# A change to a kernel

A Trainium2 kernel in Tile. Each change is traced through the code before it is run; then its result is given, and at the end why.

## The inputs

From the reference program:

~~~python
D_MODEL = 1024
BATCH = 1
SEQ = 1024
DEPTH = 2
CHUNK = 64
RMS_EPS = 1e-6
M_HEADS = 4
M_HEAD_DIM = D_MODEL // 4
M_WIDTH = M_HEADS * M_HEAD_DIM
CONV_K = 4
P_GROUPS = 4
P_WINDOWS = (2, 4, 8, 16)
P_GROUP_DIM = D_MODEL // 4
P_WIDTH = P_GROUPS * P_GROUP_DIM
A_IN = 3 * M_WIDTH + 2 * M_HEADS + 2 * P_WIDTH
A_OUT_IN = M_WIDTH + P_WIDTH
C_HEADS = 8
QK_NOPE = 128
QK_ROPE = 64
QK_HEAD = QK_NOPE + QK_ROPE
V_HEAD = 128
Q_LORA = 384
KV_LORA = 256
C_WIDTH = C_HEADS * V_HEAD
C_IN = Q_LORA + KV_LORA + QK_ROPE + C_WIDTH
ROPE_THETA = 10000.0
Q_BLOCK = 128
N_A = (DEPTH + 1) // 2
N_C = DEPTH // 2
kernel_name = 'hybrid_mlstm_pool_mla_stream'
_drawn_inputs = setup_inputs
def setup_inputs(seed: int = 0) -> dict:
    key = jax.random.key(seed)
    ks = list(jax.random.split(key, 32))
    f32 = jnp.float32
    def normal(shape, scale):
        return jax.random.normal(ks.pop(), shape, f32) * scale
    def gain(shape):
        return 1.0 + normal(shape, 0.02)
    x = normal((BATCH, SEQ, D_MODEL), 1.0)
    offsets = jax.random.randint(ks.pop(), (BATCH, 1), 0, 64) * CHUNK
    positions = (offsets + jnp.arange(SEQ)[None, :]).astype(jnp.int32)
    a_b_if = jnp.concatenate([normal((N_A, M_HEADS), 0.1),
                              jnp.linspace(3.0, 6.0, M_HEADS)[None, :] + normal((N_A, M_HEADS), 0.1)], axis=-1)
    return {
        'x': x,
        'positions': positions,
        'a_norm_g': gain((N_A, D_MODEL)),
        'a_w_in': normal((N_A, D_MODEL, A_IN), D_MODEL ** -0.5),
        'a_b_if': a_b_if,
        'a_conv_w': normal((N_A, CONV_K, M_WIDTH), CONV_K ** -0.5),
        'a_conv_b': normal((N_A, M_WIDTH), 0.02),
        'a_w_q': normal((N_A, M_HEADS, M_HEAD_DIM, M_HEAD_DIM), M_HEAD_DIM ** -0.5),
        'a_w_k': normal((N_A, M_HEADS, M_HEAD_DIM, M_HEAD_DIM), M_HEAD_DIM ** -0.5),
        'a_w_v': normal((N_A, M_HEADS, M_HEAD_DIM, M_HEAD_DIM), M_HEAD_DIM ** -0.5),
        'a_head_norm_g': gain((N_A, M_WIDTH)),
        'a_skip': gain((N_A, M_WIDTH)),
        'a_pool_w': normal((N_A, P_GROUPS, P_GROUP_DIM, P_GROUP_DIM), P_GROUP_DIM ** -0.5),
        'a_pool_scale': 1.0 + normal((N_A, P_WIDTH), 0.1),
        'a_w_out': normal((N_A, A_OUT_IN, D_MODEL), A_OUT_IN ** -0.5),
        'c_norm_g': gain((N_C, D_MODEL)),
        'c_w_in': normal((N_C, D_MODEL, C_IN), D_MODEL ** -0.5),
        'c_q_norm_g': gain((N_C, Q_LORA)),
        'c_kv_norm_g': gain((N_C, KV_LORA)),
        'c_w_uq': normal((N_C, Q_LORA, C_HEADS * QK_HEAD), Q_LORA ** -0.5),
        'c_w_ukv': normal((N_C, KV_LORA, C_HEADS * (QK_NOPE + V_HEAD)), KV_LORA ** -0.5),
        'c_qn_g': gain((N_C, QK_HEAD)),
        'c_kn_g': gain((N_C, QK_HEAD)),
        'c_w_out': normal((N_C, C_WIDTH, D_MODEL), C_WIDTH ** -0.5),
    }
def setup_inputs(seed=0):
    import zlib
    import numpy as np
    out = dict(_drawn_inputs(seed))
    spreads = {}
    factors = {'a_norm_g': 3.109,
     'a_conv_b': 4.9,
     'a_head_norm_g': 8.0,
     'a_skip': 8.0,
     'c_norm_g': 8.0,
     'c_q_norm_g': 8.0,
     'c_kv_norm_g': 8.0,
     'c_qn_g': 8.0,
     'c_kn_g': 8.0}
    for name, (base, spread) in spreads.items():
        noise = np.random.default_rng([zlib.crc32(name.encode()), seed]).standard_normal(out[name].shape)
        drawn = base * np.exp(spread * noise) if base else spread * noise
        out[name] = __import__('jax').numpy.asarray(drawn.astype(out[name].dtype))
    for name, factor in factors.items():
        out[name] = (out[name] * factor).astype(out[name].dtype)
    return out
~~~

## The kernel

This version passes the check below. Parts that the changes do not touch are left out, as marked.

~~~python
import numpy as np
from contextlib import ExitStack
import concourse.bacc as bacc
import concourse.bass as bass
import concourse.tile as tile
from concourse import mybir
from concourse.bass_utils import run_bass_kernel_spmd
from concourse.masks import make_identity
F32 = mybir.dt.float32
F32R = mybir.dt.float32r
I32 = mybir.dt.int32
AF = mybir.ActivationFunctionType
ALU = mybir.AluOpType
PSUM = bass.MemoryType.PSUM
DRAM = bass.MemoryType.DRAM
AX = mybir.AxisListType
P = 128
S = 1024
D = 1024
NT = S // P
KD = D // P
HALF = 512
EPS = 1e-6
M_HEADS = 4
HD = 256
# ... lines 26 to 28 left out
ROPE = 64
QKH = NOPE + ROPE
QL = 384
KVL = 256
QL_T = QL // P
KVL_T = KVL // P
A_XM, A_OM, A_GATE, A_ZM, A_XP, A_ZP = 0, 1024, 2048, 2056, 3080, 4104
C_CQ, C_CKV, C_KPE, C_Z = 0, QL, QL + KVL, QL + KVL + ROPE
# ... lines 37 to 41 left out
OUT_AHEAD = 3
PAD = 15
TRI = (0, 512, 896, 1152, 1280)
# ... lines 45 to 52 left out
    for _ in range(n):
# ... lines 54 to 64 left out
def hybrid(tc, ins, consts, out, dbg=None):
    nc = tc.nc
    ctx = ExitStack()
    with ctx:
        _hybrid(ctx, tc, nc, ins, consts, out, dbg)
def _hybrid(ctx, tc, nc, ins, consts, out, dbg):
    V, A, G, T, SY = nc.vector, nc.scalar, nc.gpsimd, nc.tensor, nc.sync
    x_in = ins["x"][0]
    out_d = out[0]
    def pool(name, bufs=1, **kw):
        return tc.tile_pool(name=name, bufs=bufs, reuse_waits="tile", **kw)
    cp = ctx.enter_context(tc.tile_pool(name="const", bufs=1))
    dp = ctx.enter_context(tc.tile_pool(name="dram", bufs=1, space=DRAM))
    pmm = ctx.enter_context(tc.tile_pool(name="pmm", bufs=5, space=PSUM))
    ptr = ctx.enter_context(tc.tile_pool(name="ptr", bufs=3, space=PSUM))
    y_d = dp.tile([2 * D, S], F32, name="y_d")
# ... lines 81 to 92 stand in the diff
    def add_rows(name, ap, n):
        nonlocal at
        pieces.append((at, n, ap))
        col[name] = at
        at += n
    add_rows("conv_w", ins["a_conv_w"][0].rearrange("c (k p) -> (c k) p", p=P), 32)
    add_rows("conv_b", ins["a_conv_b"].rearrange("o (k p) -> (o k) p", p=P), 8)
    add_rows("head_g", ins["a_head_norm_g"].rearrange("o (k p) -> (o k) p", p=P), 8)
    add_rows("skip", ins["a_skip"].rearrange("o (k p) -> (o k) p", p=P), 8)
    add_rows("pool_s", ins["a_pool_scale"].rearrange("o (k p) -> (o k) p", p=P), 8)
    add_rows("c_norm_g", ins["c_norm_g"].rearrange("o (k p) -> (o k) p", p=P), 8)
    add_rows("q_norm_g", ins["c_q_norm_g"].rearrange("o (k p) -> (o k) p", p=P), QL_T)
    add_rows("kv_norm_g", ins["c_kv_norm_g"].rearrange("o (k p) -> (o k) p", p=P), KVL_T)
    add_rows("qn_g", ins["c_qn_g"][:, 0:NOPE], 1)
# ... lines 107 to 119 left out
    def split(hi, lo, src, hi_eng="pool"):
        if hi_eng == "pool":
            i = G.tensor_scalar(hi, src, 1.0, 1.0, ALU.mult, ALU.mult)
        elif hi_eng == "act":
            i = A.copy(hi, src)
        else:
            i = V.tensor_copy(hi, src)
        return i, V.tensor_tensor(lo, src, hi.bitcast(F32), ALU.subtract)
    def split_scaled(hi, lo, src, scale):
        A.activation(hi, src, AF.Copy if isinstance(scale, float) else AF.Identity, scale=scale)
        V.scalar_tensor_tensor(lo, src, scale, hi.bitcast(F32), ALU.mult, ALU.subtract)
    def split_psum(hi, lo, src):
        A.copy(hi, src)
        V.tensor_tensor(lo, src, hi.bitcast(F32), ALU.subtract)
    def mm3(acc, terms, start=True, stop=True):
        n = len(terms)
        for i, ((lh, ll), (rh, rl)) in enumerate(terms):
            T.matmul(acc, lh, rh, start=start and i == 0, stop=False)
            T.matmul(acc, lh, rl, start=False, stop=False)
            T.matmul(acc, ll, rh, start=False, stop=stop and i == n - 1)
    wpool = {}
    def wload(shape, src, hi_eng="pool", own=None, into=None):
        n = int(np.prod(shape[1:]))
        queue = wpool.get("queue", SY)
        wp, WN, nst, nsp = wpool["now"] if own is None else own
        sp_, nst = wpool.get("stage", (wp, nst)) if own is None else (wp, nst)
        st = sp_.tile([P, WN], F32, name="w_st", tag="w_st", bufs=nst)
        if into is not None:
            flat = "p k n -> p (k n)"
            queue.dma_start(st[:, :n].rearrange("p (k n) -> p k n", n=shape[2]), src)
            split(into[0][:].rearrange(flat), into[1][:].rearrange(flat), st[:, :n], hi_eng)
            return into
        hi = wp.tile([P, WN], F32R, name="w_hi", tag="w_hi", bufs=nsp)
        lo = wp.tile([P, WN], F32R, name="w_lo", tag="w_lo", bufs=nsp)
        if len(shape) == 3:
            sv = st[:, :n].rearrange("p (k n) -> p k n", n=shape[2])
            hv = hi[:, :n].rearrange("p (k n) -> p k n", n=shape[2])
            lv = lo[:, :n].rearrange("p (k n) -> p k n", n=shape[2])
        else:
            sv, hv, lv = st[:, :n], hi[:, :n], lo[:, :n]
        queue.dma_start(sv, src)
        insts = split(hi[:, :n], lo[:, :n], st[:, :n], hi_eng)
        if wpool.pop("behind", None):
            for i in insts:
                tc.keep_in_program_order(i)
        return hv, lv
    def rstd_of(dst, ssq, n):
        V.tensor_scalar(dst, ssq, 1.0 / n, EPS, ALU.mult, ALU.add)
        shape = list(dst.shape)
        G.tensor_tensor(dst, dst, mhalf[:shape[0], 0:1].to_broadcast(shape), ALU.pow)
    mhalf = cp.tile([P, 1], F32, name="mhalf")
    V.memset(mhalf[:], -0.5)
    w_in = ins["a_w_in"][0]
    wctx = ExitStack()
    wpool["now"] = (wctx.enter_context(pool("weights")), 4 * (HD + 8), 2, 3)
# ... lines 175 to 182 stand in the diff
    bs = hp.tile([P, NT, 4], F32, name="bs", bufs=1)
    wst = hp.tile([P, 4, 4], F32, name="wst", bufs=1)
    wint = hp.tile([P, 4, 4], F32, name="wint", bufs=1)
    pcorr = hp.tile([P, 4, 16], F32, name="pcorr", bufs=1)
    vones = hp.tile([P, 2], F32, name="vones", bufs=1)
    vzero = hp.tile([P, 2], F32, name="vzero", bufs=1)
    def om_weights(h, parts=(0, 1)):
        width = HD + (8 if h == M_HEADS - 1 else 0)
        c0 = A_OM + h * HD
        res = []
        for kk in parts:
            wh, wl = wload([P, 4, width], w_in[kk * 512:(kk + 1) * 512, c0:c0 + width].rearrange("(k p) n -> p k n", p=P))
            res += [(wh[:, k, :], wl[:, k, :]) for k in range(4)]
# ... lines 196 to 204 stand in the diff
    def new_sig():
        sig = hp.tile([P, NT, HD], F32, name="sig", tag="sig", bufs=1)
# ... lines 207 to 217 stand in the diff
            A.activation(sq[:], xts[j][:], AF.Square, accum_out=rs[:])
            rstd_of(rs[:], rs[:], D)
            return rs
        def x_scale(j, rs):
            V.scalar_tensor_tensor(xts[j][:], xts[j][:], rs[:], gbc[:], ALU.mult, ALU.mult)
# ... lines 223 to 232 stand in the diff
        V.memset(vones[:, 0:1], 1.0)
# ... lines 234 to 265 stand in the diff
        for _ in range(n):
            if next(gen, gen) is gen:
                return
    def y_store(row0, half, src):
        SY.dma_start(y_d[row0:row0 + P, half * HALF:(half + 1) * HALF], src)
    def xm_pieces(h, xm, ws=(None, None)):
        for f in range(2):
            x0 = xm[f]
            V.memset(x0[:, PAD - 3:PAD], 0.0)
            def use(half, ps):
# ... lines 276 to 285 stand in the diff
            A.activation(acc, xm[f][:, t0 + PAD:t0 + PAD + HALF], AF.Identity,
                         bias=gcol("conv_b", ft), scale=gcol("conv_w", 3 * 8 + ft))
            for tap in range(3):
                V.scalar_tensor_tensor(acc, xm[f][:, t0 + PAD - 3 + tap:t0 + PAD - 3 + tap + HALF], gcol("conv_w", tap * 8 + ft),
# ... lines 290 to 351 stand in the diff
            return t[0:p, at:at + n]
        def small(n=NT):
            return area(0, n * 4).rearrange("p (n h) -> p n h", h=4)
        a1, a2, a3, lf = small(), small(), small(), small()
        V.scalar_tensor_tensor(a1[:], f_v, -1.0, f_v, ALU.mult, ALU.max)
        A.activation(a1[:], a1[:], AF.Exp, scale=-1.0)
        V.tensor_scalar(a2[:], a1[:], 1.0, None, ALU.add)
        A.activation(a3[:], a2[:], AF.Ln)
        V.scalar_tensor_tensor(a1[:], a2[:], -1.0, a1[:], ALU.add, ALU.subtract)
        V.reciprocal(a2[:], a2[:])
        V.tensor_tensor(a1[:], a1[:], a2[:], ALU.mult)
        V.tensor_tensor(a3[:], a3[:], a1[:], ALU.subtract)
        V.scalar_tensor_tensor(lf[:], f_v, 0.0, a3[:], ALU.min, ALU.subtract)
# ... lines 365 to 370 left out
        ps = ptr.tile([P, 512], F32, name="g_ps", tag="tr")
# ... lines 372 to 410 left out
        for i in range(NT):
# ... lines 412 to 415 left out
            dst = rr[:, :, c, TRI[ii] // P:TRI[ii + 1] // P].rearrange("p h j -> p j h")
            V.tensor_tensor(dst, a1[:, 0:n, :], r[:, i:i + n, :], ALU.add)
        pq = ptr.tile([P, 512], F32, name="g_pq", tag="tr")
        T.transpose(pq[0:80, 0:P], rr[:].rearrange("p h c n -> p (h c n)"), ident[:])
        rrow = area(1, P, 80)
        V.tensor_copy(rrow[:], pq[0:80, 0:P])
        SY.dma_start(rr_d[:].rearrange("h c (n p) -> (h c n) p", p=P), rrow[:])
        for i in range(4):
            V.tensor_tensor(a1[:, i, :], base[:, 4, :], base[:, i, :], ALU.subtract)
            V.tensor_tensor(a2[:, i, :], base[:, 4 + i, :], base[:, 4, :], ALU.subtract)
        V.tensor_tensor(a1[:, 0:4, :], a1[:, 0:4, :], bs[:, 0:4, :], ALU.add)
        mb = carry[:, 4, :].unsqueeze(1).broadcast_to([P, 4, 4])
        V.tensor_tensor(a1[:, 0:4, :], a1[:, 0:4, :], mb, ALU.subtract)
        A.activation(wst[:], a1[:, 0:4, :], AF.Exp)
# ... lines 430 to 456 stand in the diff
            vl = hb.tile([P, 4, HD + 2], F32R, name="vl", tag="vl", bufs=1)
            V.tensor_copy(vh[:, :, HD:HD + 2], vones[:].unsqueeze(1).broadcast_to([P, 4, 2]))
            V.tensor_copy(vl[:, :, HD:HD + 2], vzero[:].unsqueeze(1).broadcast_to([P, 4, 2]))
            self.vh, self.vl = vh, vl
            for jj in range(2):
                ps = pmm.tile([P, 512], F32, name="v_ps", tag="mm")
                for j2 in range(2):
                    js = slice((2 * jj + j2) * P, (2 * jj + j2 + 1) * P)
                    mm3(ps[:, j2 * HD:(j2 + 1) * HD],
                        [((xh[:, k, js], xl[:, k, js]), (wv[0][:, k, :], wv[1][:, k, :])) for k in range(2)])
                pv = ps[:].rearrange("p (j d) -> p j d", d=HD)
                split_psum(vh[:, 2 * jj:2 * jj + 2, 0:HD], vl[:, 2 * jj:2 * jj + 2, 0:HD], pv)
                yield
        def q(self, ws):
# ... lines 471 to 473 left out
            for f in range(2):
                fs = slice(f * P, (f + 1) * P)
# ... lines 476 to 478 left out
        def decay(self):
            h, c, rb = self.h, self.c, self.rb
            for i in range(4):
                tr = slice(TRI[i], TRI[i + 1])
# ... lines 483 to 485 left out
        def scores(self):
            rb, kh, kl, qh, ql = self.rb, self.kh, self.kl, self.qh, self.ql
            self.sh = sh = hb.tile([P, TRI[4]], F32R, name="sh", tag="sh", bufs=1)
            self.sl = sl_ = hb.tile([P, TRI[4]], F32R, name="sl", tag="sl", bufs=1)
            for i in range(4):
                n = HALF - i * P
                ks = slice(i * P, (i + 1) * P)
                tr = slice(TRI[i], TRI[i + 1])
# ... lines 494 to 497 left out
        def update(self):
            h, xc, vh, vl = self.h, self.xc, self.vh, self.vl
# ... lines 500 to 511 left out
            for i in range(4):
                for f, acc in enumerate((acc0, acc1)):
                    fs = slice(f * P, (f + 1) * P)
# ... lines 515 to 518 left out
        def outputs(self, sig):
            h, c, sh, sl_, vh, vl, qh, ql = self.h, self.c, self.sh, self.sl, self.vh, self.vl, self.qh, self.ql
            self.hs = hs = hb.tile([P, 4, HD], F32, name="hs", tag="hs", bufs=1)
            ssq = hb.tile([P, 4], F32, name="h_ssq", tag="h_ssq", bufs=2)
            for j in range(4):
# ... lines 524 to 526 left out
                for i in range(j + 1):
                    o = TRI[i] + (j - i) * P
                    terms.append(((sh[:, o:o + P], sl_[:, o:o + P]), (vh[:, i, :], vl[:, i, :])))
                mm3(ps[:, 0:HD + 2], terms)
                num = ps
                if self.state is not None:
                    sth, stl = self.state
                    pi = ptr.tile([P, 512], F32, name="i_ps", tag="tr")
                    js = slice(j * P, (j + 1) * P)
                    mm3(pi[:, 0:HD + 2], [((qh[:, k, js], ql[:, k, js]), (sth[:, k, :], stl[:, k, :])) for k in range(2)])
                    num = hb.tile([P, HD + 2], F32, name="num", tag="num", bufs=1)
                    A.activation(num[:], pi[:, 0:HD + 2], AF.Copy, scale=wint[:, j, h:h + 1])
                    V.tensor_tensor(num[:], ps[:, 0:HD + 2], num[:], ALU.add)
                den = num[:, HD:HD + 1]
                dn = hb.tile([P, 1], F32, name="dn", tag="dn", bufs=4)
                V.scalar_tensor_tensor(dn[:], den, -1.0, emt[:, tj, h:h + 1], ALU.mult, ALU.max)
# ... lines 543 to 550 stand in the diff
            rstd_of(rs[:], ssq[:], HD)
            for j in range(4):
                V.tensor_scalar(hs[:, j, :], hs[:, j, :], rs[:, j:j + 1], None, ALU.mult)
        def turn(self, xc):
            h, hs = self.h, self.hs
            for f in range(2):
                pt = ptr.tile([P, 512], F32, name="hT_ps", tag="tr")
                for j in range(4):
                    T.transpose(pt[:, j * P:(j + 1) * P], hs[:, j, f * P:(f + 1) * P], ident[:])
                V.scalar_tensor_tensor(xc[:, f, :], pt[:], gcol("head_g", 2 * h + f), xc[:, f, :], ALU.mult, ALU.add)
    def skip_scale(h, xc):
        for f in range(2):
            A.activation(xc[:, f, :], xc[:, f, :], AF.Copy, scale=gcol("skip", 2 * h + f))
    def head_w(name, h):
        return wload([P, 2, HD], ins[name][0, h].rearrange("(k p) n -> p k n", p=P))
    def qk_weights(h, res):
        wt = []
        for name in ("a_w_q", "a_w_k"):
            wp, WN, nst, nsp = wpool["now"]
            st = wp.tile([P, WN], F32, name="w_st", tag="w_st", bufs=nst)
            sv = st[:, 0:2 * HD].rearrange("p (k n) -> p k n", n=HD)
            SY.dma_start(sv, ins[name][0, h].rearrange("(k p) n -> p k n", p=P))
            hi = wp.tile([P, WN], F32R, name="w_hi", tag="w_hi", bufs=nsp)
            lo = wp.tile([P, WN], F32R, name="w_lo", tag="w_lo", bufs=nsp)
            ps = ptr.tile([P, 512], F32, name="wT_ps", tag="tr")
            for d in range(2):
                for k in range(2):
                    T.transpose(ps[:, d * HD + k * P:d * HD + (k + 1) * P], sv[:, k, d * P:(d + 1) * P], ident[:])
            split_psum(hi[:, 0:2 * HD], lo[:, 0:2 * HD], ps[:])
            wt.append([t[:, 0:2 * HD].rearrange("p (k n) -> p k n", n=HD) for t in (hi, lo)])
        yield
        (qh, ql), (kh, kl) = wt
        ah = hb.tile([P, 2, HD], F32R, name="ah", tag="ah", bufs=1)
        al = hb.tile([P, 2, HD], F32R, name="al", tag="al", bufs=1)
        ps = pmm.tile([P, 512], F32, name="a_ps", tag="mm")
        for f in range(2):
            fs = slice(f * P, (f + 1) * P)
            mm3(ps[:, f * HD:(f + 1) * HD], [((qh[:, d, fs], ql[:, d, fs]), (kh[:, d, :], kl[:, d, :])) for d in range(2)])
# ... lines 589 to 636 stand in the diff
        c1.split_c(xc1)
        run(c1.v(x_1, wv))
# ... lines 639 to 670 stand in the diff
        kp = order[4 * (inner - 1) + c]
        return y_d[kp * 256:(kp + 1) * 256, (2 - row) * HALF:(3 - row) * HALF].rearrange("(k p) t -> p k t", p=P)
    def w_src(inner, colb, c):
        kp = order[4 * (inner - 1) + c]
        return w_out[kp * 256:(kp + 1) * 256, (colb - 1) * HALF:colb * HALF].rearrange("(k p) n -> p k n", p=P)
    def fetch(pl, tag, bufs, src, n=2 * HALF):
        st = pl.tile([P, n], F32, name="o_" + tag, tag=tag, bufs=bufs)
        tc.keep_in_program_order(SY.dma_start(st[:, 0:2 * HALF].rearrange("p (k n) -> p k n", n=HALF), src))
        return st[:, 0:2 * HALF]
    def pair(t):
        return t.rearrange("p (k n) -> p k n", n=HALF)
    def operand(pl, tags, bufs, src, n=2 * HALF):
        hi = pl.tile([P, n], F32R, name=tags[0], tag=tags[0], bufs=bufs)
        lo = pl.tile([P, n], F32R, name=tags[1], tag=tags[1], bufs=bufs)
# ... lines 685 to 688 left out
    def b_op(src):
        wp, WN, nst, nsp = wpool["now"]
        return operand(wp, ("w_hi", "w_lo"), nsp, src, WN)
    def early(src):
        wp, WN, nst, nsp = wpool["now"]
        return fetch(wp, "w_st", nst, src, WN)
    L, R = slice(0, HALF), slice(HALF, D)
    def banks(n):
        kinds = [(pmm, "mm")] * 4 if n % 2 == 0 else [(pmm, "mm")] + [(ptr, "tr")] * 3
        return [bank.tile([P, 512], F32, name="o_ps", tag=tag) for bank, tag in kinds]
    def chunk_mm(pss, ao, bo, c, js=range(4)):
        for j in js:
            sl = slice(j * P, (j + 1) * P)
            mm3(pss[j][:], [((ao[0][:, k, sl], ao[1][:, k, sl]), (bo[0][:, k, :], bo[1][:, k, :])) for k in range(2)],
# ... lines 703 to 719 stand in the diff
    tctx = ExitStack()
    tp_ = tctx.enter_context(pool("sums_b"))
    x1t = [op.tile([P, D], F32, name="x1t", tag="x1t", bufs=8) for _ in range(NT)]
    S1, S2, T1, T2 = {}, {}, {}, {}
    ST, TMP = 6, 3
    def stage(src):
        return fetch(sp, "st", ST, src)
    def tmp():
        return sp.tile([P, 2 * HALF], F32, name="o_tmp", tag="tmp", bufs=4)[:]
# ... lines 729 to 742 left out
    def sums(n, c):
        if (n, c) in ops:
            return
        if n == 1:
            a_, b_ = raw[n, c] = tmp(), tmp()
# ... lines 748 to 758 left out
        elif n == 4:
            a_, w21 = raw[n, c]
# ... lines 761 to 766 left out
    def evict(n, j, ps):
        r1, r2 = x1t[4 + j], x1t[j]
        if n == 0:
            A.copy(r1[:, L], ps)
        elif n == 1:
            A.copy(r2[:, L], ps)
        elif n == 2:
            A.copy(r2[:, R], ps)
        elif n == 3:
            tt(r1[:, R], ps, r1[:, L], ALU.add)
            tt(r2[:, L], r1[:, R], r2[:, L], ALU.add)
            tt(r1[:, R], r1[:, R], r2[:, R], ALU.add)
            tt(r2[:, R], r2[:, L], r2[:, R], ALU.add)
            G.dma_start(r2[:], x_in[j * P:(j + 1) * P, :], accum_op=ALU.add)
        elif n == 4:
            tt(r2[:, L], r2[:, L], ps, ALU.subtract)
            G.dma_start(r1[:], x_in[(4 + j) * P:(5 + j) * P, :], accum_op=ALU.add)
        elif n == 5:
            tt(r1[:, L], ps, r1[:, L], ALU.add)
        else:
            tt(r1[:, R], ps, r1[:, R], ALU.add)
    def norm_stats(tp, srcs):
        ssq = tp.tile([P, 4], F32, name="nt_ssq", tag="nt_ssq", bufs=4)
        for j, xt in enumerate(srcs):
# ... lines 791 to 795 left out
        for j, xt in enumerate(srcs):
# ... lines 797 to 802 left out
            ps = ptr.tile([P, 512], F32, name="nt_ps", tag="tr")
# ... lines 804 to 853 left out
    pl = banks(6)
# ... lines 855 to 863 left out
    CW = C_Z // 2
# ... lines 865 to 867 left out
    def u_weights(c0):
        ws = []
        for k0 in range(0, KD, 3):
            kn = min(3, KD - k0)
            wh, wl = wload([P, kn, CW], w_c[k0 * P:(k0 + kn) * P, c0:c0 + CW].rearrange("(k p) n -> p k n", p=P))
            ws += [(wh[:, k, :], wl[:, k, :]) for k in range(kn)]
        return ws
    def u_tiles(c0, ws, js):
        for j in js:
            sl = slice(j * P, (j + 1) * P)
            ps = pmm.tile([P, 512], F32, name="u_ps", tag="mm")
            mm3(ps[:, 0:CW], [((x1h[:, k, sl], x1l[:, k, sl]), ws[k]) for k in range(KD)])
            A.copy(u[:, j, c0:c0 + CW], ps[:, 0:CW])
    ws = u_weights(0)
    u_tiles(0, ws, range(0, 4))
    x1_turn(1)
    octx.close()
    lc = ctx.enter_context(pool("lc", side="right"))
    cqh = lc.tile([P, QL_T, S], F32R, name="cqh", tag="cqh", bufs=1)
# ... lines 887 to 892 stand in the diff
    cgq = lc.tile([P, NT, ROPE], F32, name="cgq")
    sgq = lc.tile([P, NT, ROPE], F32, name="sgq")
    RH = ROPE // 2
    def rope(rp, src, cg, sg, n, eng):
        shape = [P, n, ROPE]
        ra = rp.tile(shape, F32, name="rope_a", tag=f"rope_a{n}", bufs=1 if n == NT else 2)
        rb = rp.tile(shape, F32, name="rope_b", tag=f"rope_b{n}", bufs=1 if n == NT else 2)
        eng.tensor_tensor(ra[:], src, cg, ALU.mult)
        eng.tensor_tensor(rb[:], src, sg, ALU.mult)
        eng.tensor_tensor(ra[:, :, 0:RH], ra[:, :, 0:RH], rb[:, :, RH:ROPE], ALU.subtract)
        eng.tensor_tensor(ra[:, :, RH:ROPE], ra[:, :, RH:ROPE], rb[:, :, 0:RH], ALU.add)
        return ra
    def rope_tables(rp, cgk, sgk):
# ... lines 906 to 909 left out
        pp = ptr.tile([P, 512], F32, name="pos_ps", tag="tr")
# ... lines 911 to 937 left out
        for k, part in ((k2, unit[0]), (k1, big[3]), (k1, big[4]), (k2, unit[1]), (k1, big[5]), (k1, big[6]),
                        (k2, unit[2]), (k1, big[7]), (k2, unit[3]), (k1, big[8])):
# ... lines 940 to 961 left out
        for c0, n in ((C_CQ, QL), (C_CKV, KVL)):
# ... lines 963 to 973 left out
        for c0, n, gname, dh, dl in ((C_CQ, QL, "q_norm_g", cqh, cql), (C_CKV, KVL, "kv_norm_g", ckh, ckl)):
# ... lines 975 to 980 left out
        wh, wl = wload([P, KD, P], w_c[:, C_Z + h * P:C_Z + (h + 1) * P].rearrange("(k p) n -> p k n", p=P))
        for half in range(2):
# ... lines 983 to 991 left out
    ws = u_weights(CW)
# ... lines 993 to 1000 left out
        sq = cin.tile([P, ROPE], F32, name="kpe_sq", tag="kpe_sq", bufs=2)
# ... lines 1002 to 1011 left out
    for src, dst in ((krh, kroh), (krl, krol)):
        for half in range(2):
# ... lines 1014 to 1023 left out
        wh, wl = wload([P, KVL_T, 2 * P], w_ukv[:, h * 2 * P:(h + 1) * 2 * P].rearrange("(k p) n -> p k n", p=P), own=wkv_own)
        knh = kvp.tile([P, S], F32R, name="knh", tag="knh", bufs=2)
        knl = kvp.tile([P, S], F32R, name="knl", tag="knl", bufs=2)
        vh = kvp.tile([P, NT, P], F32R, name="vh2", tag="vh2", bufs=2)
        vl = kvp.tile([P, NT, P], F32R, name="vl2", tag="vl2", bufs=2)
        rkb = kvp.tile([P, S], F32, name="rkb", tag="rkb", bufs=1)
        res += [knh, knl, vh, vl, rkb]
        ssq = kvp.tile([P, NT], F32, name="k_ssq", tag="k_ssq", bufs=2)
# ... lines 1032 to 1051 left out
        for half in range(2):
# ... lines 1053 to 1058 left out
        ps = ptr.tile([P, 512], F32, name="rk_ps", tag="tr")
# ... lines 1060 to 1180 left out
        later, after = [], []
# ... lines 1182 to 1292 left out
def kernel(**inputs):
    nc = bacc.Bacc("TRN2", target_bir_lowering=False, num_devices=1)
    arrays, ins, consts = {}, {}, {}
# ... lines 1296 to 1298 left out
        ins[name] = nc.dram_tensor(f"in_{name}_dram", a.shape, mybir.dt.from_np(a.dtype), kind="ExternalInput").ap()
    for name, a in _consts().items():
        arrays[f"const_{name}_dram"] = a
        consts[name] = nc.dram_tensor(f"const_{name}_dram", a.shape, mybir.dt.from_np(a.dtype), kind="ExternalInput").ap()
# ... lines 1303 to 1307 left out
~~~

## The check

Each version is built for the chip and then run in the instruction-level simulator with its race detector on. The run must end, and the outputs must be finite and agree with the reference within bounds. A version can fail by a data race, a semaphore race, a deadlock, NaN or inf, wrong values, a read of memory that it has not written, or a refusal by the build. The simulator fills memory that was never written with NaN and refuses most reads of bytes that still belong to an earlier tile. Tile gives a tile its slot at its first write; tiles of one tag take their slots in the order in which the code first writes them, while other ready work may be reordered; a deadlock over slots is found when the kernel is built. The race detector takes semaphore waits and drains, with what follows from them, as order. Queue order serves between TensorE's matmuls and transposes, except in the row-tile case below; on another engine it does not order a compute instruction's write after an earlier compute instruction's read, whatever the distance. It also counts as data races, when nothing orders them, two engines on one PSUM bank and 32-partition quadrant, reads included; two matmuls from different row tiles of one tiling mode into one bank and quadrant; and two Pool instructions in which different Q7 cores both read or both write the same 16 partitions, the cores being counted from each operand's start partition. A wait on an engine's compute instruction covers its earlier compute instructions. Most reads of SBUF or PSUM bytes last written under another tensor's name are refused, padding included.

## Change 1, to the kernel above

~~~diff
--- before.py
+++ after.py
@@ -81,12 +81,11 @@
     x1_d = dp.tile([S, D], F32, name="x1_d")
     rr_d = dp.tile([M_HEADS, 2, TRI[4]], F32, name="rr_d")
     z_d = dp.tile([D, S], F32, name="z_d")
+    zs_d = dp.tile([D, S], F32, name="zs_d")
     oz_d = dp.tile([D, S], F32, name="oz_d")
     rk_d = dp.tile([C_HEADS, S], F32, name="rk_d")
     ident = cp.tile([P, P], F32, name="ident")
     make_identity(nc, ident)
-    identr = cp.tile([P, P], F32R, name="identr")
-    V.tensor_copy(identr[:], ident[:])
     col = {}
     at = 0
     pieces = []
@@ -175,8 +174,19 @@
     xctx = ExitStack()
     hp = xctx.enter_context(pool("heads"))
     xp_ = xctx.enter_context(pool("xnT"))
-    xnh = xp_.tile([P, KD, S], F32R, name="xnh")
-    xnl = xp_.tile([P, KD, S], F32R, name="xnl")
+    def block(pl, name):
+        return tuple(pl.tile([P, 4, HALF], F32R, name=name + part, bufs=1) for part in ("h", "l"))
+    XB = {(r, c): block(xp_, f"x{r}{c}") for r in range(2) for c in range(2)}
+    sctx_ = ExitStack()
+    xs_ = sctx_.enter_context(pool("xsums", side="right"))
+    XS = [block(xs_, f"xs{i}") for i in range(4)]
+    def x_half(half, k):
+        b = XB[half, k // 4]
+        return b[0][:, k % 4, :], b[1][:, k % 4, :]
+    def x_tile(j, k):
+        b, sl = XB[j // 4, k // 4], slice((j % 4) * P, (j % 4 + 1) * P)
+        return b[0][:, k % 4, sl], b[1][:, k % 4, sl]
+    ph = {}
     gt = hp.tile([P, NT, 8], F32, name="gt", bufs=1)
     bif = hp.tile([P, 8], F32, name="bif", bufs=1)
     emt = hp.tile([P, NT, 4], F32, name="emt", bufs=1)
@@ -196,9 +206,8 @@
         return res
     def om_tile(h, sig, ws, j):
         width = HD + (8 if h == M_HEADS - 1 else 0)
-        sl = slice(j * P, (j + 1) * P)
         ps = pmm.tile([P, 512], F32, name="om_ps", tag="mm")
-        mm3(ps[:, 0:width], [((xnh[:, k, sl], xnl[:, k, sl]), ws[k]) for k in range(KD)])
+        mm3(ps[:, 0:width], [(x_tile(j, k), ws[k]) for k in range(KD)])
         A.activation(sig[:, j, :], ps[:, 0:HD], AF.Sigmoid)
         if width > HD:
             V.tensor_tensor(gt[:, j, :], ps[:, HD:width], bif[:], ALU.add)
@@ -207,11 +216,11 @@
         return sig
     with pool("xload") as tp:
         gbc = tp.tile([P, D], F32, name="gbc", bufs=1)
-        xts = []
+        xts = {}
         def load_x(j):
-            xt = tp.tile([P, D], F32, name="x_t", tag="x_t", bufs=8)
+            xt = tp.tile([P, D], F32, name="x_t", tag="x_t", bufs=5)
             SY.dma_start(xt[:], x_in[j * P:(j + 1) * P, :])
-            xts.append(xt)
+            xts[j] = xt
         def x_stats(j):
             rs = tp.tile([P, 1], F32, name="x_rs", tag="x_rs", bufs=4)
             sq = tp.tile([P, D], F32, name="x_sq", tag="x_sq", bufs=1)
@@ -223,10 +232,10 @@
         load_x(0)
         SY.dma_start(gbc[:], ins["a_norm_g"].to_broadcast([P, D]))
         x_scale(0, x_stats(0))
-        load_x(1)
+        load_x(4)
         ws = om_weights(M_HEADS - 1, (0,))
         ws += om_weights(M_HEADS - 1, (1,))
-        for j in range(2, NT):
+        for j in (1, 5, 2):
             load_x(j)
         SY.dma_start(bif[:], ins["a_b_if"].to_broadcast([P, 8]))
         SY.dma_start(pcorr[:].rearrange("p g w -> p (g w)"), consts["pool_corr"].to_broadcast([P, 64]))
@@ -234,32 +243,48 @@
         V.memset(vones[:, 1:2], 0.0)
         V.memset(vzero[:], 0.0)
         sig3 = new_sig()
-        def x_turn(j):
-            xt = xts[j]
-            js = slice(j * P, (j + 1) * P)
-            for k0 in range(0, KD, 4):
-                ps = ptr.tile([P, 512], F32, name="nt_ps", tag="tr")
-                for k in range(4):
-                    T.transpose(ps[:, k * P:(k + 1) * P], xt[:, (k0 + k) * P:(k0 + k + 1) * P], ident[:])
-                split_psum(xnh[:, k0:k0 + 4, js], xnl[:, k0:k0 + 4, js], ps[:].rearrange("p (k t) -> p k t", t=P))
-        x_scale(1, x_stats(1))
-        for j in range(NT):
-            if j + 2 < NT:
-                x_scale(j + 2, x_stats(j + 2))
-            x_turn(j)
-            if j > 0:
-                om_tile(M_HEADS - 1, sig3, ws, j - 1)
-            if j == 5:
+        def x_turn(p):
+            ts_ = slice(p * P, (p + 1) * P)
+            v = {}
+            for r in range(2):
+                for c in range(2):
+                    bank, tag = (pmm, "mm") if r and c else (ptr, "tr")
+                    ps = bank.tile([P, 512], F32, name="nt_ps", tag=tag)
+                    for k in range(4):
+                        T.transpose(ps[:, k * P:(k + 1) * P], xts[p + 4 * r][:, (4 * c + k) * P:(4 * c + k + 1) * P], ident[:])
+                    v[r, c] = ps[:].rearrange("p (k t) -> p k t", t=P)
+                    split_psum(XB[r, c][0][:, :, ts_], XB[r, c][1][:, :, ts_], v[r, c])
+            tmp_ = [hp.tile([P, PAD + S], F32, name="xsum", tag="px", bufs=2) for _ in range(2)]
+            s_ = [t[:, i * HALF:(i + 1) * HALF].rearrange("p (k t) -> p k t", t=P) for t in tmp_ for i in range(2)]
+            A.copy(s_[0], v[0, 0])
+            V.tensor_tensor(s_[2], v[1, 0], s_[0], ALU.subtract)
+            V.tensor_tensor(s_[0], v[0, 1], s_[0], ALU.add)
+            V.tensor_tensor(s_[1], s_[0], v[1, 0], ALU.subtract)
+            V.tensor_tensor(s_[3], v[1, 1], s_[1], ALU.subtract)
+            for i in range(4):
+                split(XS[i][0][:, :, ts_], XS[i][1][:, :, ts_], s_[i], "act")
+        x_scale(4, x_stats(4))
+        for p in range(4):
+            for j in (p + 1, p + 5):
+                if p < 3:
+                    if j not in xts:
+                        load_x(j)
+                    x_scale(j, x_stats(j))
+            x_turn(p)
+            if p > 0:
+                for j in (p - 1, p + 3):
+                    om_tile(M_HEADS - 1, sig3, ws, j)
+            if p == 2:
                 load_columns(tp)
-        om_tile(M_HEADS - 1, sig3, ws, NT - 1)
+        for j in (3, 7):
+            om_tile(M_HEADS - 1, sig3, ws, j)
     def feat_w(c0):
         return wload([P, KD, P], w_in[:, c0:c0 + P].rearrange("(k p) n -> p k n", p=P))
     def feat_pieces(c0, use, w=None):
         wh, wl = w or feat_w(c0)
         for half in range(2):
-            sl = slice(half * HALF, (half + 1) * HALF)
             ps = pmm.tile([P, 512], F32, name="fp_ps", tag="mm")
-            mm3(ps[:], [((wh[:, k, :], wl[:, k, :]), (xnh[:, k, sl], xnl[:, k, sl])) for k in range(KD)])
+            mm3(ps[:], [((wh[:, k, :], wl[:, k, :]), x_half(half, k)) for k in range(KD)])
             use(half, ps)
             yield
     def run(gen, n=10 ** 6):
@@ -276,10 +301,10 @@
                 A.copy(x0[:, PAD + half * HALF:PAD + (half + 1) * HALF], ps[:])
             yield from feat_pieces(A_XM + h * HD + f * P, use, ws[f])
     def new_xm():
-        return [hp.tile([P, PAD + S], F32, name="xm", tag="px", bufs=3) for _ in range(2)]
+        return [hp.tile([P, PAD + S], F32, name="xm", tag="px", bufs=2) for _ in range(2)]
     def conv(h, c, xm):
         t0 = c * HALF
-        xc = hp.tile([P, 2, HALF], F32, name="xc", tag="xc", bufs=2)
+        xc = ph["now"].tile([P, 2, HALF], F32, name="xc", tag="xc", bufs=4)
         for f in range(2):
             ft = 2 * h + f
             acc = xc[:, f, :]
@@ -290,62 +315,116 @@
                                        acc, ALU.mult, ALU.add)
             A.activation(acc, acc, AF.Silu)
         return xc
-    def xp_pieces(g, x0s):
+    def seven(c0, loc, done):
+        pp = ph["now"]
+        wp, WN, nst, nsp = wpool["now"]
+        N = 4 * 2 * P
+        def raw(kk):
+            st = wp.tile([P, WN], F32, name="w_st", tag="w_st", bufs=nst)
+            v = st[:, 0:N].rearrange("p (k n) -> p k n", n=2 * P)
+            SY.dma_start(v, w_in[kk * 512:(kk + 1) * 512, c0:c0 + 2 * P].rearrange("(k p) n -> p k n", p=P))
+            return v
+        def operands(src, n=2 * P):
+            hi = wp.tile([P, WN], F32R, name="w_hi", tag="w_hi", bufs=nsp)
+            lo = wp.tile([P, WN], F32R, name="w_lo", tag="w_lo", bufs=nsp)
+            hv, lv = (t[:, 0:4 * n].rearrange("p (k n) -> p k n", n=n) for t in (hi, lo))
+            split(hv, lv, src, "act")
+            return hv, lv
+        def product(w, f, x):
+            ps = pmm.tile([P, 512], F32, name="w7_ps", tag="mm")
+            fs = slice(f * P, (f + 1) * P)
+            mm3(ps[:], [((w[0][:, k, fs], w[1][:, k, fs]), (x[0][:, k, :], x[1][:, k, :])) for k in range(4)])
+            return ps[:]
+        def tt(o, a_, b_, op_):
+            V.tensor_tensor(o, a_, b_, op_)
+        F0, F1 = slice(0, P), slice(P, 2 * P)
+        r1, r2 = raw(0), raw(1)
+        ta, tb = (pp.tile([P, 4, 2 * P], F32, name=n_, tag=n_, bufs=1) for n_ in ("ta", "tb"))
+        od = operands(r1[:, :, F0], P)
+        tt(ta[:, :, F0], r1[:, :, F1], r1[:, :, F0], ALU.subtract)
+        tt(tb[:, :, F0], r2[:, :, F1], ta[:, :, F0], ALU.subtract)
+        tt(tb[:, :, F1], tb[:, :, F0], r2[:, :, F0], ALU.subtract)
+        oc = operands(tb[:])
+        tt(ta[:, :, F1], r2[:, :, F1], r1[:, :, F1], ALU.subtract)
+        ob = operands(ta[:])
+        A.copy(loc(0, 1), product(od, 0, XB[1, 0]))
+        yield
+        tt(loc(1, 1), product(oc, 0, XS[1]), loc(0, 1), ALU.add)
+        yield
+        tt(loc(0, 0), product(ob, 1, XS[2]), loc(1, 1), ALU.add)
+        yield
+        ps = product(ob, 0, XS[0])
+        tt(loc(1, 0), ps, loc(0, 0), ALU.add)
+        done(1, 0)
+        tt(loc(1, 1), ps, loc(1, 1), ALU.add)
+        yield
+        oa = operands(r2)
+        tt(loc(0, 0), loc(0, 0), product(oc, 1, XB[0, 1]), ALU.subtract)
+        done(0, 0)
+        yield
+        tt(loc(1, 1), product(oa, 1, XS[3]), loc(1, 1), ALU.add)
+        done(1, 1)
+        yield
+        tt(loc(0, 1), product(oa, 0, XB[1, 1]), loc(0, 1), ALU.add)
+        done(0, 1)
+        yield
+    def xp_unit(g, x0s):
         for f in range(2):
-            x0 = hp.tile([P, PAD + S], F32, name="px", tag="px", bufs=3)
+            x0 = hp.tile([P, PAD + S], F32, name="px", tag="px", bufs=2)
             G.memset(x0[:, 0:PAD], 0.0)
             x0s.append(x0)
-            def use(half, ps):
-                A.copy(x0[:, PAD + half * HALF:PAD + (half + 1) * HALF], ps[:])
-            yield from feat_pieces(A_XP + g * HD + f * P, use)
+        return seven(A_XP + g * HD, lambda f, half: x0s[f][:, PAD + half * HALF:PAD + (half + 1) * HALF], lambda f, half: None)
+    def gate_unit(c0, zs, then):
+        for f in range(2):
+            for half in range(2):
+                zs[f, half] = ph["now"].tile([P, HALF], F32, name="zp", tag="z", bufs=4)
+        def done(f, half):
+            A.activation(zs[f, half][:], zs[f, half][:], AF.Silu)
+            then(f, half, zs[f, half][:])
+        return seven(c0, lambda f, half: zs[f, half][:], done)
     def windows(g, x0s, half):
         w = WINDOWS[g]
-        mh = hb.tile([P, 2, HALF], F32R, name="mh", tag="xh", bufs=2)
-        ml = hb.tile([P, 2, HALF], F32R, name="ml", tag="xl", bufs=2)
+        mh = ph["now"].tile([P, 2, HALF], F32R, name="mh", tag="mh", bufs=1)
+        ml = ph["now"].tile([P, 2, HALF], F32R, name="ml", tag="ml", bufs=1)
         for f in range(2):
             x0 = x0s[f][:, half * HALF:half * HALF + PAD + HALF]
             src, at, step = x0, 0, 1
             while step < w:
-                dst = hp.tile([P, PAD + HALF], F32, name="pa", tag="pa", bufs=2)
+                dst = ph["now"].tile([P, PAD + HALF], F32, name="pa", tag="pa", bufs=2)
                 G.tensor_tensor(dst[:, at + step:], src[:, at + step:], src[:, at:PAD + HALF - step], ALU.add)
                 src, at, step = dst, at + step, 2 * step
             mean = src[:, PAD:]
             if half == 0:
                 V.tensor_tensor(mean[:, 0:16], mean[:, 0:16], pcorr[:, g, :], ALU.mult)
             V.scalar_tensor_tensor(mean, mean, 1.0 / w, x0[:, PAD:], ALU.mult, ALU.subtract)
-            split(mh[:, f, :], ml[:, f, :], mean)
+            split(mh[:, f, :], ml[:, f, :], mean, "act")
         return mh, ml
-    def zp_pieces(g, f, zs):
-        def use(half, ps):
-            z = hp.tile([P, HALF], F32, name="zp", tag="z", bufs=3)
-            A.activation(z[:], ps[:], AF.Silu)
-            zs.append(z)
-        yield from feat_pieces(A_ZP + g * HD + f * P, use)
-    def pool_out(g, f, wg, mixes, zs):
-        fs = slice(f * P, (f + 1) * P)
-        for half in range(2):
-            mh, ml = mixes[half]
-            ps = pmm.tile([P, 512], F32, name="pool_ps", tag="mm")
+    def pool_out(g, half, wg, mix, zs):
+        mh, ml = mix
+        for f in range(2):
+            fs = slice(f * P, (f + 1) * P)
+            ps = ptr.tile([P, 512], F32, name="pool_ps", tag="tr")
             mm3(ps[:], [((wg[0][:, k, fs], wg[1][:, k, fs]), (mh[:, k, :], ml[:, k, :])) for k in range(2)])
-            z = zs[half]
+            z = zs[f, half]
             V.scalar_tensor_tensor(z[:], ps[:], gcol("pool_s", 2 * g + f), z[:], ALU.mult, ALU.mult)
             y_store(D + g * HD + f * P, half, z[:])
-    def zm_pieces(h, xcs, ws=(None, None)):
-        for f in range(2):
-            def use(c, ps):
-                z = hp.tile([P, HALF], F32, name="z", tag="z", bufs=3)
-                A.activation(z[:], ps[:], AF.Silu)
-                y = xcs[c][:, f, :]
-                V.tensor_tensor(y, y, z[:], ALU.mult)
-                y_store(h * HD + f * P, c, y)
-            yield from feat_pieces(A_ZM + h * HD + f * P, use, ws[f])
+    def z_times(h, f, c, xcs, z):
+        y = xcs[c][:, f, :]
+        V.tensor_tensor(y, y, z, ALU.mult)
+        y_store(h * HD + f * P, c, y)
+    def zm_pieces(h, f, use, w=None):
+        def evict(c, ps):
+            z = ph["now"].tile([P, HALF], F32, name="z", tag="z", bufs=3)
+            A.activation(z[:], ps[:], AF.Silu)
+            use(c, z[:])
+        return feat_pieces(A_ZM + h * HD + f * P, evict, w)
     def gate_math():
         flat = "p j h -> p (j h)"
         i_v = gt[:, :, 0:4]
         f_v = gt[:, :, 4:8]
         scratch = []
         for _ in range(3):
-            scratch.append([hp.tile([P, HALF], F32, name="z", tag="z", bufs=3), 0])
+            scratch.append([ph["now"].tile([P, HALF], F32, name="z", tag="z", bufs=4), 0])
         def area(i, n, p=P):
             t, at = scratch[i]
             scratch[i][1] = at + n
@@ -430,27 +509,56 @@
         V.tensor_tensor(a2[:, 0:4, :], a2[:, 0:4, :], r[:, 4:8, :], ALU.add)
         V.tensor_tensor(a2[:, 0:4, :], a2[:, 0:4, :], mb, ALU.add)
         A.activation(wint[:], a2[:, 0:4, :], AF.Exp)
-    wxm = []
-    for f in range(2):
-        wpool["behind"] = True
-        wxm.append(feat_w(A_XM + (M_HEADS - 1) * HD + f * P))
+    pctx = ExitStack()
+    ph["now"] = pctx.enter_context(pool("pooling"))
     gate_math()
+    F = {}
+    def front(h):
+        xm = new_xm()
+        yield from xm_pieces(h, xm)
+        xc0 = conv(h, 0, xm)
+        x_0 = split_x([t[:, PAD:PAD + HALF] for t in xm])
+        xc1 = conv(h, 1, xm)
+        x_1 = split_x([t[:, PAD + HALF:PAD + S] for t in xm])
+        F[h] = xc0, xc1, x_0, x_1
+        yield
+    def store_z(h):
+        return lambda f, half, z: SY.dma_start(zs_d[h * HD + f * P:h * HD + (f + 1) * P, half * HALF:(half + 1) * HALF], z)
+    first = front(M_HEADS - 1)
+    for g in reversed(range(M_HEADS)):
+        x0s, zs = [], {}
+        run(xp_unit(g, x0s))
+        mix = windows(g, x0s, 0)
+        if g > 0:
+            run(gate_unit(A_ZM + g * HD, {}, store_z(g)))
+        zp = gate_unit(A_ZP + g * HD, zs, lambda f, half, z: None)
+        run(zp)
+        wg = wload([P, 2, HD], ins["a_pool_w"][0, g].rearrange("(k p) n -> p k n", p=P), "act")
+        pool_out(g, 0, wg, mix, zs)
+        mix = windows(g, x0s, 1)
+        if g == 0:
+            run(first, 4)
+        pool_out(g, 1, wg, mix, zs)
+    pctx.close()
+    sctx_.close()
+    pctx = ExitStack()
+    ph["now"] = pctx.enter_context(pool("memory"))
     bctx = ExitStack()
     hb = bctx.enter_context(pool("mlstm", side="right"))
+    def split_x(srcs, tags=("xh", "xl"), bufs=2):
+        xh = hb.tile([P, 2, HALF], F32R, name="xh", tag=tags[0], bufs=bufs)
+        xl = hb.tile([P, 2, HALF], F32R, name="xl", tag=tags[1], bufs=bufs)
+        for f in range(2):
+            split(xh[:, f, :], xl[:, f, :], srcs[f])
+        return xh, xl
     class Chunk:
         def __init__(self, h, c, state):
             self.h, self.c, self.state = h, c, state
             self.rb = hb.tile([P, TRI[4]], F32, name="rb", tag="rb", bufs=1)
             SY.dma_start(self.rb[:], rr_d[h:h + 1, c, :].to_broadcast([P, TRI[4]]))
-        def split_x(self, srcs, tags=("xh", "xl"), bufs=2):
-            xh = hb.tile([P, 2, HALF], F32R, name="xh", tag=tags[0], bufs=bufs)
-            xl = hb.tile([P, 2, HALF], F32R, name="xl", tag=tags[1], bufs=bufs)
-            for f in range(2):
-                split(xh[:, f, :], xl[:, f, :], srcs[f])
-            return xh, xl
         def split_c(self, xc):
             self.xc = xc
-            self.kh, self.kl = self.split_x([xc[:, f, :] for f in range(2)], ("kh", "kl"), 1)
+            self.kh, self.kl = split_x([xc[:, f, :] for f in range(2)], ("kh", "kl"), 1)
         def v(self, xhl, wv):
             xh, xl = xhl
             vh = hb.tile([P, 4, HD + 2], F32R, name="vh", tag="vh", bufs=1)
@@ -543,8 +651,7 @@
                 V.scalar_tensor_tensor(dn[:], den, 1.0, dn[:], ALU.mult, ALU.max)
                 V.reciprocal(dn[:], dn[:])
                 V.scalar_tensor_tensor(hs[:, j, :], num[:, 0:HD], dn[:], sig[:, tj, :], ALU.mult, ALU.mult)
-                sq = hb.tile([P, HD], F32, name="h_sq", tag="h_sq", bufs=1)
-                A.activation(sq[:], hs[:, j, :], AF.Square, accum_out=ssq[:, j:j + 1])
+                A.activation(self.rb[:, 0:HD], hs[:, j, :], AF.Square, accum_out=ssq[:, j:j + 1])
                 if j == 1:
                     yield
             rs = hb.tile([P, 4], F32, name="h_rs", tag="h_rs", bufs=2)
@@ -589,48 +696,49 @@
         flat = "p k n -> p (k n)"
         split_scaled(ah[:].rearrange(flat), al[:].rearrange(flat), ps[:], HD ** -0.5)
         res += [ah, al]
+    def om_pieces(h, sig):
+        ws = om_weights(h)
+        for j in range(NT):
+            om_tile(h, sig, ws, j)
+            yield
+    run(first)
     for h in reversed(range(M_HEADS)):
-        g = h
-        x0s = []
-        fill = xp_pieces(g, x0s)
-        xm = new_xm()
-        run(xm_pieces(h, xm, wxm if h == M_HEADS - 1 else (None, None)))
-        xc0 = conv(h, 0, xm)
-        c0 = Chunk(h, 0, None)
-        x_0 = c0.split_x([t[:, PAD:PAD + HALF] for t in xm])
-        xc1 = conv(h, 1, xm)
-        x_1 = c0.split_x([t[:, PAD + HALF:PAD + S] for t in xm])
+        xc0, xc1, x_0, x_1 = F.pop(h)
         if h == M_HEADS - 1:
-            sig = sig3
-            run(fill, 2)
+            sig, fill = sig3, iter(())
         else:
             sig = new_sig()
-            ws = om_weights(h)
-            for j in range(NT):
-                om_tile(h, sig, ws, j)
-        wv = head_w("a_w_v", h)
+            fill = om_pieces(h, sig)
+        held = []
+        if h:
+            ahead = front(h - 1)
+        else:
+            ahead = zm_pieces(0, 0, lambda c, z: held.append((c, z)))
+        c0 = Chunk(h, 0, None)
+        run(fill, 2)
         wa = []
         qk = qk_weights(h, wa)
         run(qk, 1)
-        v0 = c0.v(x_0, wv)
+        run(fill, 2)
+        v0 = c0.v(x_0, head_w("a_w_v", h))
         run(v0, 1)
         run(qk)
         run(v0)
         c0.split_c(xc0)
         c0.q(wa)
         c0.decay()
-        run(fill, 1)
+        run(fill, 2)
         c0.scores()
-        run(fill, 1)
+        run(fill)
         upd = c0.update()
         run(upd, 1)
         skip_scale(h, xc0)
         out0 = c0.outputs(sig)
         run(out0, 1)
-        run(fill, 1)
+        if h:
+            run(ahead, 1)
         run(upd)
         run(out0)
-        run(fill)
         wv = head_w("a_w_v", h)
         c1 = Chunk(h, 1, c0.after)
         c1.decay()
@@ -639,32 +747,29 @@
         c1.q(wa)
         skip_scale(h, xc1)
         c0.turn(xc0)
-        wg = wload([P, 2, HD], ins["a_pool_w"][0, g].rearrange("(k p) n -> p k n", p=P))
-        mixes = [windows(g, x0s, half) for half in range(2)]
-        zs = []
-        zp = zp_pieces(g, 0, zs)
-        run(zp, 1)
+        run(ahead, 1)
         c1.scores()
-        run(zp)
+        run(ahead, 1)
         out1 = c1.outputs(sig)
         run(out1, 1)
-        zs1 = []
-        zp = zp_pieces(g, 1, zs1)
-        run(zp, 1)
+        run(ahead)
         run(out1)
-        pool_out(g, 0, wg, mixes, zs)
-        run(zp)
-        pool_out(g, 1, wg, mixes, zs1)
         c1.turn(xc1)
-        if h > 0:
-            run(zm_pieces(h, (xc0, xc1)))
+        if h:
+            for f in range(2):
+                for c in range(2):
+                    z = ph["now"].tile([P, HALF], F32, name="z", tag="z", bufs=3)
+                    SY.dma_start(z[:], zs_d[h * HD + f * P:h * HD + (f + 1) * P, c * HALF:(c + 1) * HALF])
+                    z_times(h, f, c, (xc0, xc1), z[:])
+        for c, z in held:
+            z_times(0, 0, c, (xc0, xc1), z)
     bctx.close()
     w_out = ins["a_w_out"][0]
     octx = ExitStack()
     op = octx.enter_context(pool("aout", side="right"))
     actx = ExitStack()
     aop = actx.enter_context(pool("aops", side="right"))
-    order = [v for h in reversed(range(M_HEADS)) for v in (4 + h, h)]
+    order = list(reversed(range(2 * M_HEADS)))
     NC = 4
     AB, BB = 4, 3
     def y_src(inner, row, c):
@@ -703,17 +808,18 @@
                 start=c == 0, stop=c == NC - 1)
     def tt(o, a_, b_, op_):
         V.tensor_tensor(o, a_, b_, op_)
-    wz = [feat_w(A_ZM + f * P) for f in range(2)]
+    wz = feat_w(A_ZM + P)
     ops, raw = {}, {}
     raw1 = [(fetch(op, "x1t", 8, y_src(1, 1, c)), fetch(op, "x1t", 8, w_src(1, 1, c))) for c in range(NC)]
     a1 = [a_op(r[0]) for r in raw1]
     ops[0, 0] = (a1[0], b_op(raw1[0][1]))
-    zm0 = zm_pieces(0, (xc0, xc1), wz)
-    run(zm0, 2)
+    zm0 = zm_pieces(0, 1, lambda c, z: z_times(0, 1, c, (xc0, xc1), z), wz)
+    run(zm0, 1)
     ops[0, 1] = (a1[1], b_op(raw1[1][1]))
     run(zm0)
     for c in range(2, NC):
         raw[0, c] = a1[c], raw1[c][1]
+    pctx.close()
     xctx.close()
     sctx = ExitStack()
     sp = sctx.enter_context(pool("sums"))
@@ -887,6 +993,8 @@
     cql = lc.tile([P, QL_T, S], F32R, name="cql", tag="cql", bufs=1)
     ckh = lc.tile([P, KVL_T, S], F32R, name="ckh", tag="ckh", bufs=1)
     ckl = lc.tile([P, KVL_T, S], F32R, name="ckl", tag="ckl", bufs=1)
+    identr = lc.tile([P, P], F32R, name="identr")
+    V.tensor_copy(identr[:], ident[:])
     kroh = lc.tile([P, S], F32R, name="kroh", tag="kroh", bufs=1)
     krol = lc.tile([P, S], F32R, name="krol", tag="krol", bufs=1)
     sskpe = lc.tile([P, NT], F32, name="sskpe")
~~~

### Trace

1. Hunks in order.
- `zs_d` is added in DRAM; `identr` moves from `cp` to `lc`.
- `xnh`/`xnl` become `XB` (4 block pairs) and `XS` (4 block pairs, right side).
- `x_t` drops from 8 to 5 bufs, loads are reordered, and `x_turn` works on row-tile pairs with `px` scratch.
- `px` drops to 2 bufs; `xc` moves to `ph["now"]` with 4 bufs.
- `seven`, `xp_unit` and `gate_unit` compute products with seven multiplications.
- `windows` and the z helpers move to `ph["now"]`, and the PSUM tile of `pool_out` to `ptr`; the pooling phase now precedes the memory phase.
- `split_x` becomes a function; the `h_sq` tile is replaced by `self.rb`.
- The head loop interleaves `om_pieces` as `fill` and `front(h - 1)` as `ahead`; `order` and the closing `zm` work change.

2. Is the seven-product algebra right? Let A11, A12, A21, A22 be `XB[0,0]`, `XB[0,1]`, `XB[1,0]`, `XB[1,1]`, and let B11, B12 be the columns of `r1` and B21, B22 those of `r2`.
- `XS` = A11+A12, A11+A12-A21, A21-A11, A22-A11-A12+A21.
- `ta` = (B12-B11, B22-B12). `tb` = (B11-B12+B22, that minus B21).
- U = `loc(1,1)` = A21·B11 + (A11+A12-A21)(B11-B12+B22).
- `loc(0,0)` = U+(A21-A11)(B22-B12) = A11·B11+A12(B11-B12+B22). Subtracting A12 times the second half of `tb` leaves A11·B11+A12·B21, which is correct.
- `loc(1,0)` sums to A11·B12+A12·B22.
- `loc(1,1)` plus `ps` is (A11+A12)B22+A21(B12-B22); the B22·`XS[3]` product makes it A21·B12+A22·B22.
- `loc(0,1)` is A21·B11+A22·B21. All four outputs are exact.

3. Are the new VectorE operands legal? `V.tensor_tensor(s_[2], v[1, 0], s_[0], ...)` and its neighbours each have one PSUM input. The Trainium skill (PSUM page) says that a second PSUM input would be read as zeros; here none occurs. In `seven`, `ps` or `product(...)` pairs with an SBUF `loc`. Legal.

4. Do `x_t` slots suffice? The loads are 0, 4, 1, 5, 2, then 6 at p=1, and 3 and 7 at p=2. Tile 6 takes tile 0's slot after `x_turn(0)` in code order; 3 and 7 take those of 4 and 1, both turned by `x_turn(1)`. The order closes.

5. Does the space fit during `xload`? Bytes per partition:
- `XB`+`XS` 131072, `sig` 8192, `px` 8320, weights 8·4224 = 33792.
- The small `hp` tiles are about 992.
- `gbc`, five `x_t`, `x_sq` and `x_rs` make 4096+20480+4096+128 = 28800.
- `ident` and `mhalf` are about 544.

The sum is 211712 against roughly 212992. The column table and `load_columns` staging are left out, so the final total cannot be formed. The pooling phase has `ta`, `tb` 8192, `z` 8192, `mh`, `ml` 8192 and `pa` 4224, again 28800. The printed lines show no excess, though little is spare.

6. Slots within `seven`: `w_st` has 2 bufs for `r1`, `r2`. `w_hi` has 3 for `od`, `oc`, `ob`. The fourth, `oa`, takes `od`'s slot, whose last reader `product(od, 0, ...)` precedes it. The sequence advances.

7. Pooling tags: `z` has 4 bufs. `gate_math` takes 3; each `gate_unit` takes 4 that end in a store or in `pool_out`. The single `mh` is read by `pool_out(g, 0, ...)` before the second `windows`. At g=0, `run(first, 4)` stops at the fourth piece, so both `conv` calls wait for the memory pool, where `xc` has 4 bufs. `px` tiles of g=0 were last read by the second `windows`. Nothing is stuck.

8. `zs_d`: heads 3, 2, 1 are written by `store_z(g)` and only those are read under `if h:`. Head 0 uses `held` and `zm0`. Every read has its writer.

9. `self.rb[:, 0:HD]` as square output: does a later reader want the old values? `scores` precedes `outputs`, and `outputs` does not unpack `rb`. The body of `update` is partly left out, but its printed unpacking has only `h, xc, vh, vl`. No printed reader is harmed.

10. Weight slots in the head loop, with `wpool["now"] = (..., 4 * (HD + 8), 2, 3)`, so `w_hi` and `w_lo` have 3 slots. For h=3, `fill` is empty: `qk_weights` takes two (q, k) and `head_w` the third. Fits.

11. For h=2, `fill = om_pieces(h, sig)`. `run(fill, 2)` executes `om_weights(h)`, two `wload` calls (omA, omB), then tiles j=0 and 1. Every later `om_tile` reads both, since its `mm3` runs k=0..7. Both stay live until j=7.
Then `run(qk, 1)` allocates a `w_hi` for q, which fills the third slot, and one for k. Does k find a slot?
- q is freed only by the `a_ps` product, which also reads `kh`; that needs k.
- omA and omB are freed only after the j=7 matmuls.

So k must wait for j=7.

12. Can j=2..7 be scheduled ahead of k? They do not read k, and other ready work may be reordered, so the question turns on the PSUM tag `mm`. The code's first writes in `mm` are: `om_ps` j=0,1; `om_ps` j=2,3 (second `run(fill, 2)`); `v_ps` of `run(v0, 1)`; `a_ps` of `run(qk)`; more; `om_ps` j=4,5 only after `c0.decay()`; j=6,7 after `c0.scores()`.
Tiles of one tag are first written in code order, so j=4 cannot start before `v_ps`. `v_ps` multiplies by `head_w("a_w_v", h)`, whose `w_hi` follows k in tag `w_hi`.
Cycle: k's `w_hi` → omA/omB release → `om_tile` 7 → `mm` order behind `v_ps` → `wv` → k's `w_hi`. `a_ps` closes a second cycle directly, as it reads k and also stands before j=4. The five `pmm` banks do not help, since the order and not the count blocks.

13. Does anything free a slot otherwise? `ahead` of h=3 was drained by `run(ahead)`, so it holds none, and the three slots are all taken by omA, omB and q. No printed line between raises `nsp`. The removed code ran all eight `om_tile` calls before loading `wv` and q/k, so this overlap is new.

14. Remaining places: `xh` slots are released by `c0.v` and `c1.v` before `front(h - 1)` splits; four `xc` cover two heads; `held` keeps 2 of 3 `z`; `order` is still a permutation used on both operands. `identr` is written in `lc`; early uses, if any, would be in left-out lines.

15. Weighing: the slot cycle at h=2 exists on every schedule that keeps tag order and would be met while building. The tight space of step 5 is only possible. The forecast is a deadlock over `w_hi`/`w_lo` slots found by the build.

Verdict before the run: it deadlocks (chance of passing: 8 in 100).

### Result

The version deadlocked.

~~~text
DeadlockException: Deadlock detected!
Tile xh_3903 (needed by I-3905, InstTensorScalarPtr from kernel.py::121) is waiting for a slot of tag 'kh' of pool 'mlstm' (bufs=1); all of that tag's slots are held by xh_3549.
Tile vh_3909 (needed by I-3911, InstTensorCopy from kernel.py::566) is waiting for a slot of tag 'vh' (without tag= or offset=, a tile's tag is its name) of pool 'mlstm' (bufs=1); all of that tag's slots are held by vh_3498.
Tile vl_3910 (needed by I-3912, InstTensorCopy from kernel.py::567) is waiting for a slot of tag 'vl' (without tag= or offset=, a tile's tag is its name) of pool 'mlstm' (bufs=1); all of that tag's slots are held by vl_3499.
Tile xm_4702 (needed by I-4704, InstMemset from kernel.py::299) is waiting for a slot of tag 'px' of pool 'heads' (bufs=2); all of that tag's slots are held by xm_3780, xm_3781.
Tile rb_3893 (needed by I-3894, InstDMACopy from kernel.py::558) is waiting for a slot of tag 'rb' (without tag= or offset=, a tile's tag is its name) of pool 'mlstm' (bufs=1); all of that tag's slots are held by rb_3352.
Tile w_hi_3431 (needed by I-3438, InstTensorCopy from kernel.py::131) is waiting for a slot of tag 'w_hi' (without tag= or offset=, a tile's tag is its name) of pool 'weights' (bufs=3); all of that tag's slots are held by w_hi_3355, w_hi_3361, w_hi_3420.
Tile w_st_3887 (needed by I-3890, InstDMACopy from kernel.py::159) is waiting for a slot of tag 'w_st' (without tag= or offset=, a tile's tag is its name) of pool 'weights' (bufs=2); all of that tag's slots are held by w_st_3492, w_st_3783.
Tile z_4269 (needed by I-4270, InstDMACopy from kernel.py::762) is waiting for a slot of tag 'z' (without tag= or offset=, a tile's tag is its name) of pool 'memory' (bufs=3); all of that tag's slots are held by z_4257, z_4261, z_4265.
Tile kT_ps_3743 (needed by I-3744, InstMatmult from kernel.py::615) is waiting for a slot of tag 'tr' of pool 'ptr' (bufs=3); all of that tag's slots are held by kT_ps_3733, kT_ps_3738, wT_ps_3433.
[cut]
~~~

## Trying a fix

Steps 11 and 12 found it: `w_hi_3431`, needed by I-3438, is the k weight, and `w_hi_3355`, `w_hi_3361` and `w_hi_3420` are omA, omB and q. The message is cut. The repair must consume q and k before `fill` takes its pair of slots.

~~~diff
--- before.py
+++ after.py
@@ -716,14 +716,14 @@
             ahead = zm_pieces(0, 0, lambda c, z: held.append((c, z)))
         c0 = Chunk(h, 0, None)
-        run(fill, 2)
         wa = []
         qk = qk_weights(h, wa)
         run(qk, 1)
-        run(fill, 2)
         v0 = c0.v(x_0, head_w("a_w_v", h))
         run(v0, 1)
         run(qk)
+        run(fill, 2)
         run(v0)
         c0.split_c(xc0)
+        run(fill, 2)
         c0.q(wa)
         c0.decay()
~~~

With q, k and v in the three slots, `a_ps` can run and frees two of them for omA and omB, while v keeps the third until `run(v0)`. All eight `om_tile` calls still end before `outputs` and before `ahead` loads weights. No tile or byte is added. What remains is a fault the deadlock hid, chiefly a race, the left-out lines of `update`, or accuracy of the seven products. Chance of passing: 76 in 100.

The patched version passed the check.

The pass confirms that the fault is gone and that no second one stood behind it for these inputs; the patched version was not run on a chip. The patch cures the cycle and moves only the first four `om_tile` calls of a head, and the om loads, behind the product that consumes q and k. Neither placement of `run(fill, 2)` was tested alone. "The repair must consume q and k before `fill` takes its pair" is false: draining `fill` before `qk_weights` also frees the slots.

## Why change 1 failed

The rule that decides the case is that tiles of one tag are first written in code order, from the stated check. With all three slots held, an `om_tile` that would free one cannot move ahead when its `mm` tile comes after one whose product needs the waiting load. Before the change, all eight `om_tile` calls ran before `wv`, q and k were loaded, so the last readers of the om halves stood ahead of every load and product that used q, k or v.

On a chip. The build stops while the instructions are being ordered, so no program exists and nothing reaches a chip.

The trace in hindsight. Steps 11 and 12 decided it, and they hold. The message confirms the slots; it prints neither the `mm` link nor the head, so h=2 rests on the code.

Step 4 is false in "both turned by `x_turn(1)`": `x_turn(p)` turns `xts[p]` and `xts[p + 4]`, so tile 4 is turned by `x_turn(0)`. Its conclusion stands.

Step 5's 211712 and 28800 recount correctly. Its doubt about space is settled by the patched version, which builds with those lines. Steps 9 and 14 leaned on left-out lines of `update` and on possible early `identr` uses; the pass shows no harm from either.

To carry over. When a generator that holds weight slots across yields is interleaved with other loads of the same tag, count the live slots at each pause, and check that the instructions which would free them do not depend, through the order of a second tag or in any other way, on the load that waits.
